# A change to a kernel

A Trainium2 kernel in raw Bass. Each change is traced through the code before it is run; then its result is given, and at the end why.

## The inputs

From the reference program:

~~~python
D_MODEL = 1024
BATCH = 1
SEQ = 128
DEPTH = 1
DEC_BATCH = 1
DEC_SEQ = 512
PAST_LEN = 128
GRID_W = 64
SSD_EXPAND = 2
SSD_D_INNER = SSD_EXPAND * D_MODEL
SSD_HEADDIM = 64
SSD_HEADS = SSD_D_INNER // SSD_HEADDIM
SSD_GROUPS = 8
D_STATE = 128
CONV_W = 5
CHUNK = 128
XBC_DIM = SSD_D_INNER + 2 * SSD_GROUPS * D_STATE
N_HEADS = 16
N_KV_HEADS = 4
HEAD_DIM = D_MODEL // N_HEADS
Q_BLOCK = 128
ROPE_THETA = 10000.0
N_KEYS = 128
N_EXPERTS = N_KEYS * N_KEYS
PEER_HEADS = 8
PEER_TOPK = 16
PEER_DQ = 256
TOK_BLOCK = 128
EPS = 1e-6
IN_SIZES = (SSD_D_INNER, XBC_DIM, SSD_HEADS, SSD_HEADS, N_HEADS * HEAD_DIM,
            N_KV_HEADS * HEAD_DIM, N_KV_HEADS * HEAD_DIM, D_MODEL, D_MODEL)
IN_DIM = SSD_D_INNER + XBC_DIM + 2 * SSD_HEADS + N_HEADS * HEAD_DIM + 2 * N_KV_HEADS * HEAD_DIM + 2 * D_MODEL
kernel_name = "hybrid_ssd_gqa_peer_diffusion_step"
~~~

The reference program's inputs, by name, type and shape:

~~~text
x_prompt: float32 [1, 128, 1024]
x_sample: float32 [1, 512, 1024]
cache_k: float32 [1, 1, 128, 4, 64]
cache_v: float32 [1, 1, 128, 4, 64]
state_ssm_fwd: float32 [1, 1, 32, 64, 128]
state_ssm_bwd: float32 [1, 1, 32, 64, 128]
c: float32 [1, 1024]
c_ctx: float32 [1024]
w_ada: float32 [1, 1024, 6144]
b_ada: float32 [1, 6144]
norm1_w: float32 [1, 1024]
norm2_w: float32 [1, 1024]
w_in: float32 [1, 1024, 9792]
conv_w: float32 [1, 5, 4096]
conv_b: float32 [1, 4096]
a_log_f: float32 [1, 32]
a_log_b: float32 [1, 32]
dt_bias_f: float32 [1, 32]
dt_bias_b: float32 [1, 32]
d_skip: float32 [1, 32]
ssd_norm_w: float32 [1, 2048]
w_ssd_out: float32 [1, 2048, 1024]
q_norm_w: float32 [1, 64]
k_norm_w: float32 [1, 64]
w_attn_out: float32 [1, 1024, 1024]
w_o: float32 [1, 1024, 1024]
w_pq: float32 [1, 1024, 2048]
peer_keys: float32 [1, 8, 2, 128, 128]
peer_u: float32 [1, 16384, 1024]
peer_v: float32 [1, 16384, 1024]
final_norm_w: float32 [1024]
~~~

## The kernel

This version passes the check below. Parts that the changes do not touch are left out, as marked.

~~~python
from contextlib import ExitStack
import concourse.bass as bass
from concourse import mybir
F32 = mybir.dt.float32
F32R = mybir.dt.float32r
U32 = mybir.dt.uint32
BF16 = mybir.dt.bfloat16
ALU = mybir.AluOpType
ACT = mybir.ActivationFunctionType
AX = mybir.AxisListType
P = 128
D = 1024
KD = D // P
T = 640
NT = T // P
# ... lines 16 to 18 left out
HEADS, HP, NS, GROUPS = 32, 64, 128, 8
# ... lines 20 to 23 left out
PH, TOPK, NKEYS = 8, 16, 128
SLOTS = PH * TOPK
NTS = 2
TS = NTS * P
TD = T - TS
NTD = NT - NTS
RING = 8
# ... lines 31 to 63 left out
        self.nc, self.K = nc, K
    def load(self, sp, n, slot):
        K = self.K
# ... lines 67 to 71 left out
        K = self.K
# ... lines 73 to 77 left out
        K = self.K
# ... lines 79 to 82 left out
        K = self.K
# ... lines 84 to 86 left out
        K = self.K
# ... lines 88 to 93 left out
def mm3(nc, out, lhs, rhs, first, last):
# ... lines 95 to 97 left out
    return nc.tensor.matmul(out, ll, rh, start=False, stop=last)
def phase_modulate(nc, K, ctx):
    S = Stream(nc, K)
    sem = K.phase_semaphores(ctx)
    sb = lambda n, s, d=F32: ctx.enter_context(nc.sbuf_tensor(n, s, d))
# ... lines 103 to 199 left out
    def _(dve):
# ... lines 201 to 216 left out
        for b in range(2):
            nc.vector.tensor_tensor(modc[:, 8 * b:8 * b + 8, :].rearrange("p (j h) c -> p j h c", h=2),
                                    ps_col[:, 2 * b:2 * b + 2, :].rearrange("p h (j x) -> p j h x", j=4)[:, :, :, 0:2],
                                    b_col[:, 8 * b:8 * b + 8].rearrange("p (j h) -> p j h", h=2).unsqueeze(3).to_broadcast([P, 4, 2, 2]),
# ... lines 221 to 234 left out
    K.x_turned, K.ada_taken, K.steps_split, K.steps_moved, K.lows_done = xT_done, ada_used, dtw_lo, dt_ev, hlo_done
    K.steps_mm, K.masks_made = dt_mm, iota_done
    @block.tensor
    def _(pe):
# ... lines 239 to 272 left out
        for kd in range(KD):
            pe.wait_ge(hlo_done, kd + 1)
            for lhs, rhs, first, last in ((dth, K.hT[0], kd == 0, False), (dth, K.hT[1], False, False), (dtl, K.hT[0], False, kd == KD - 1)):
                for h in range(2):
                    mm = nc.tensor.matmul(ps_dt[h][0:64, 0:TH], lhs[:, kd, :], rhs[:, kd, h * TH:(h + 1) * TH], start=first, stop=last)
# ... lines 278 to 284 left out
def phase_tokens(nc, K, ctx):
    S = Stream(nc, K)
    sem = K.phase_semaphores(ctx)
    sb = lambda n, s, d=F32: ctx.enter_context(nc.sbuf_tensor(n, s, d))
# ... lines 289 to 398 left out
    def _(pool):
# ... lines 400 to 403 left out
        for n, w in enumerate((wq, wk)):
            for f in range(2):
                part = w[:, :].rearrange("p (a f d) -> p a f d", a=2, f=2)[:, :, f, :].unsqueeze(1).to_broadcast([P, 4, 2, 16])
# ... lines 407 to 481 left out
    def _(dve):
        K.enter(dve)
        k = [0]
        def link(ins):
            k[0] += 1
            ins.then_inc(chain, 1)
            dve.wait_ge(chain, k[0])
        heads = lambda ap: ap.rearrange("p (h d) -> p h d", d=HD)
        def normed(i, t):
# ... lines 491 to 501 left out
            nc.vector.tensor_tensor(heads(x), heads(ps[t][:, 0:n * HD]), s.unsqueeze(2).to_broadcast([P, n, HD]),
# ... lines 503 to 507 left out
            if t == 0:
                full = w[:, :].unsqueeze(1).to_broadcast([P, n, HD])
# ... lines 510 to 521 left out
            tab = lambda f, j: rope[:, 0 if i < 2 else 1, f, j, t - 1].unsqueeze(1).to_broadcast([P, n, 2, 16])
            qo = (o[:, :] if i < 2 else kd[:, :, 0, :]).rearrange("p (h a f d) -> p h a f d" if i < 2 else "p h (a f d) -> p h a f d", a=2, f=2, d=16)
            for f, (j, op) in enumerate(((0, ALU.subtract), (1, ALU.add))):
                link(nc.vector.tensor_tensor(t1[:, 0:n], a, tab(0, j), ALU.mult))
                link(nc.vector.tensor_tensor(t2[:, 0:n], b, tab(1, 1 - j), ALU.mult))
                last = nc.vector.tensor_tensor(qo[:, :, :, f, :], t1[:, 0:n], t2[:, 0:n], op)
                if f == 0 or i == 2:
                    link(last)
                else:
                    last.then_inc(src_done, 1)
# ... lines 532 to 540 left out
        b3 = bias[:, :].unsqueeze(1).to_broadcast([P, NT, 64])
# ... lines 542 to 556 left out
        nc.vector.tensor_tensor(dtA[:, :, :], K.dt[:, :, :], nega[:, :].unsqueeze(1).to_broadcast([P, NT, 64]),
# ... lines 558 to 569 left out
        for i in range(PAIRS):
# ... lines 571 to 575 left out
            if i == 0:
                dve.wait_ge(small, 32)
                dve.wait_ge(tr_done, turn[COLS] + 1)
                for b in range(2):
                    nc.vector.tensor_tensor(modc[:, 8 * b:8 * b + 8, :].rearrange("p (j h) c -> p j h c", h=2),
                                            ps_t[turn[COLS] % 2][:, 2 * b:2 * b + 2, :].rearrange("p h (j x) -> p j h x", j=4)[:, :, :, 0:2],
                                            b_col[:, 24 + 8 * b:32 + 8 * b].rearrange("p (j h) -> p j h", h=2).unsqueeze(3).to_broadcast([P, 4, 2, 2]),
# ... lines 583 to 596 left out
    def _(pe):
        K.enter(pe)
        def rows(b):
# ... lines 600 to 662 left out
        def sums_by_head():
            pe.wait_ge(row_ev, 1)
            for c in range(NT):
                for d, tri in enumerate((K.tri_le, K.tri_ge)):
                    at, cols = 32 * d + 64 * (c // 4), slice(c % 4 * P, (c % 4 + 1) * P)
                    mm = nc.tensor.matmul(ps_row[at:at + 32, cols], dtA[:, c, 32 * d:32 * d + 32], tri[:, :], start=True, stop=True)
            mm.then_inc(sums_mm, 1)
        pe.wait_ge(row_zero, 1)
        rows(0)
# ... lines 672 to 676 left out
        rows(1)
# ... lines 678 to 681 left out
        rows(2)
        unit(4)
        unit(5)
        rows(3)
# ... lines 686 to 690 left out
def phase_attention(nc, K, ctx):
    S = Stream(nc, K)
    sem = K.phase_semaphores(ctx)
    sb = lambda n, s, d=F32: ctx.enter_context(nc.sbuf_tensor(n, s, d))
    SCALE = float(HD) ** -0.5
    STEPS = [(hp, qt) for hp in range(NH // 2) for qt in range(1, NT)]
# ... lines 697 to 699 left out
    J = len(STEPS)
# ... lines 701 to 710 left out
    nb = sb("a_nb", [P, J, 2, 2]); nmax = sb("a_nmax", [P, J, 2, 2]); sm = sb("a_sum", [P, J, 2, 2]); rc = sb("a_rc", [P, J, 2, 2])
# ... lines 712 to 746 left out
    def _(pe):
        def qk(j):
# ... lines 749 to 751 left out
            def score(e, at, n, q_tile, key):
                rows = slice(64 * e, 64 * e + 64)
                return nc.tensor.matmul(ps_s[:, e, at:at + n], K.QT[rows, hp, q_tile * P:(q_tile + 1) * P],
                                        K.KT[rows, hp // 2, key:key + n], start=True, stop=True)
# ... lines 756 to 774 left out
        def pv(i):
            hp, half = PARTS[i]
            kv = slice((hp // 2) * HD, (hp // 2 + 1) * HD)
            rows = [slice(64 * e, 64 * e + 64) for e in range(2)]
            pe.wait_ge(ptev, 2 * (4 * hp + 2 * half + 2))
            if half == 0:
                for e in range(2):
                    nc.tensor.matmul(ps_o[rows[e], 2 * P:3 * P], K.vals[:, 0, kv], PT0[:, e, :], start=True, stop=True)
            for kt in range(NT):
                for e in range(2):
                    mm = nc.tensor.matmul(ps_o[rows[e], 0:2 * P], K.vals[:, kt + 1, kv], PT[i % 2][:, e, kt, :],
# ... lines 786 to 820 left out
    def _(dve):
        K.enter(dve)
        dve.wait_ge(par_in, 32)
        def maxima(j):
            dve.wait_ge(sc_done, 2 * j + 2)
            ins = nc.vector.tensor_reduce(nmax[:, j, :, 0], scores, axis=AX.X, op=ALU.max, negate=True)
            if first(j):
                ins = nc.vector.tensor_reduce(nmax[:, j, :, 1], scores0, axis=AX.X, op=ALU.max, negate=True)
            ins.then_inc(mx_done, 1)
            dve.wait_ge(mx_done, j + 1)
            n = 2 if first(j) else 1
            nc.vector.tensor_scalar(nb[:, j, :, 0:n], nmax[:, j, :, 0:n], SCALE, None, ALU.mult).then_inc(nb_done, 1)
        def normalise(j, e):
# ... lines 834 to 837 left out
            ins = nc.vector.tensor_scalar(prob[j % 2][:, e, :], prob[j % 2][:, e, :], rc[:, j, e, 0:1], None, ALU.mult)
            if first(j):
                ins = nc.vector.tensor_scalar(prob0[:, e, :], prob0[:, e, :], rc[:, j, e, 1:2], None, ALU.mult)
            ins.then_inc(pn_done, 1)
        def output(i):
# ... lines 843 to 846 left out
            at = P + 2 * P * half
            nc.vector.tensor_copy(K.QT[:, hp, at:at + 2 * P], ps_o[:, 0:2 * P]).then_inc(oev, 1)
# ... lines 849 to 882 left out
        K.last_output = lambda dve: output(len(PARTS) - 1)
        K.last_convolution = last_convolution
        K.leave(dve)
    @block.scalar
    def _(act):
        K.enter(act)
        act.wait_ge(zero, 1)
        def exponentials(j, e):
# ... lines 891 to 893 left out
            ins = nc.scalar.activation(prob[j % 2][:, e, :], scores[:, e, :], ACT.Exp, bias=nb[:, j, e, 0:1], scale=SCALE,
                                       accum_out=sm[:, j, e, 0:1])
            if first(j):
                ins = nc.scalar.activation(prob0[:, e, :], scores0[:, e, :], ACT.Exp, bias=nb[:, j, e, 1:2], scale=SCALE,
                                           accum_out=sm[:, j, e, 1:2])
            ins.then_inc(exp_done, 1)
        def evacuate(j, e):
# ... lines 901 to 905 left out
            at = P * ((qt - 1) % 2)
            nc.scalar.activation(PT[i % 2][:, e, 0:4, at:at + P], ps_t[:, :, :], ACT.Copy)
            if first(j):
                nc.scalar.activation(PT0[:, e, :], first_turn, ACT.Copy)
            nc.scalar.activation(PT[i % 2][:, e, 4, at:at + P], last_turn, ACT.Copy).then_inc(ptev, 1)
# ... lines 911 to 935 left out
        K.last_silu = lambda act: silu(GROUPS - 1)
        K.leave(act)
    K.last_store, K.xc_out = (lambda sp: store_xc(sp, GROUPS - 1)), xc_out
    K.all_sums, K.outputs_copied = pv_done, oev
def phase_attn_out(nc, K, ctx):
    S = Stream(nc, K)
    sem = K.phase_semaphores(ctx)
    sb = lambda n, s, d=F32: ctx.enter_context(nc.sbuf_tensor(n, s, d))
# ... lines 944 to 1020 left out
    K.yb_evicted, K.yb_out = ev_done, out_done
def phase_ssd(nc, K, ctx):
    S = Stream(nc, K)
    sem = K.phase_semaphores(ctx)
    sb = lambda n, s, d=F32: ctx.enter_context(nc.sbuf_tensor(n, s, d))
    pb = lambda n, s: ctx.enter_context(nc.psum_tensor(n, s, F32))
    XW = HPG * HP
    STEPS = GROUPS * NT
# ... lines 1029 to 1058 left out
    def per_head(ap, n):
        return ap.unsqueeze(len(ap.shape)).to_broadcast(list(ap.shape) + [n])
    def decay(row, c, g):
        return K.decay[:, row, 4 * g + c * HEADS:4 * g + c * HEADS + HPG]
    PIECES = [(u, i) for u in range(N_ZG) for i in range(NT if u % 2 == 0 else 4)]
    def pieces_by(q):
        last = len(PIECES) - 4
        if q < 0:
            return 0
        return (q + 1) * last // STEPS if q < STEPS else last + min(4, q - STEPS)
# ... lines 1069 to 1085 left out
    def _(sp):
# ... lines 1087 to 1123 left out
        for q in range(SLOTQ + 1):
# ... lines 1125 to 1130 left out
            if q >= 1:
# ... lines 1132 to 1134 left out
                if f is not None:
# ... lines 1136 to 1146 left out
    def _(pool):
        K.enter(pool)
        pool.wait_ge(par_in, 16)
        def carry(g, n):
# ... lines 1151 to 1154 left out
            pool.wait_ge(st_done, NT * g + (ORDER.index(c) + 1))
# ... lines 1156 to 1170 left out
        def mask(b):
            rows = sums[b % 2][:, :, :, :]
            pool.wait_ge(sums_in[b % 2], 16 * (b // 2 + 1))
            nc.gpsimd.tensor_tensor(rows, rows, outside[:, :, :].unsqueeze(2).to_broadcast([P, 2, HPG, P]), ALU.add).then_inc(masked, 1)
# ... lines 1175 to 1178 left out
        for q in range(SLOTQ):
# ... lines 1180 to 1185 left out
            if b is not None:
# ... lines 1187 to 1192 left out
    def _(pe):
# ... lines 1194 to 1230 left out
        def piece(u, i):
# ... lines 1232 to 1243 left out
            else:
# ... lines 1245 to 1249 left out
                for k in range(4 * half, 4 * half + 4):
                    for lhs, rhs, first, last in ((wh, K.hT[0], k == 0, False), (wh, K.hT[1], False, False),
                                                  (wl, K.hT[0], False, k == KD - 1)):
                        for h in range(2):
                            mm = nc.tensor.matmul(ps_g[:, h, 0:TH], lhs[:, k, cols], rhs[:, k, h * TH:(h + 1) * TH],
                                                  start=first, stop=last)
                if half:
                    mm.then_inc(g_mm, 1)
        for q in range(SLOTQ):
# ... lines 1259 to 1268 left out
            if f is not None:
                outputs(f)
            if b is not None:
                scores(b)
            if a is not None:
# ... lines 1274 to 1278 left out
    def _(act):
# ... lines 1280 to 1297 left out
        def exps(b):
# ... lines 1299 to 1303 left out
            for d, out in enumerate((M[b % 2], B[b % 2])):
                for h in range(HPG):
                    at = c * HEADS + 4 * g + h
                    nc.scalar.activation(out[:, h, :], sums[b % 2][:, d, h, :], ACT.Exp,
                                         bias=K.offsets[:, d, at:at + 1]).then_inc(E_done, 1)
# ... lines 1309 to 1338 left out
        for q in range(SLOTQ + 1):
            a, b, f = ssd_steps(q)
            todo = pieces_of(q) if q < SLOTQ else []
            if b is not None:
# ... lines 1343 to 1345 left out
            if ssd_steps(q - 1)[2] is not None:
# ... lines 1347 to 1349 left out
            if a is not None:
# ... lines 1351 to 1357 left out
    def _(dve):
        K.enter(dve)
        def weighted(a):
# ... lines 1361 to 1364 left out
            for d, row in ((0, 1), (1, 4)):
                ins = nc.vector.tensor_tensor(heads(xs[a % 2][:, d, :]), heads(xb[g % 2][:, c, 0:XW]), per_head(decay(row, c, g), HP),
                                              ALU.mult)
            ins.then_inc(xs_done, 1)
        def mix(b):
# ... lines 1370 to 1374 left out
            nc.vector.tensor_tensor(m, m, ps_sc.unsqueeze(1).to_broadcast([P, HPG, P]), ALU.mult).then_inc(M_done, 1)
        def finish(f):
# ... lines 1377 to 1382 left out
            if c:
                at = 4 * g + c * HEADS
                nc.vector.tensor_tensor(t3[:, :, :].rearrange("p a (h d) -> p a h d", h=HPG),
                                        ps_so[:, :, :].rearrange("p a (h d) -> p a h d", h=HPG),
                                        per_head(K.decay[:, 0:4:3, at:at + HPG], HP), ALU.mult).then_inc(t3_done, 1)
# ... lines 1388 to 1398 left out
        for q in range(SLOTQ + 1):
# ... lines 1400 to 1402 left out
            if f is not None:
                finish(f)
            if a is not None:
                weighted(a)
            if b is not None:
# ... lines 1408 to 1411 left out
def phase_ssd_out(nc, K, ctx):
    S = Stream(nc, K)
    sem = K.phase_semaphores(ctx)
    sb = lambda n, s, d=F32: ctx.enter_context(nc.sbuf_tensor(n, s, d))
# ... lines 1416 to 1419 left out
    K.merged_hi_last = sb("o_mhl", [P, 2, T], F32R)
# ... lines 1421 to 1426 left out
    K.merged_hi = sb("o_mh", [P, 6, T], F32R)
    ps = [[ctx.enter_context(nc.psum_tensor(f"o_ps{s}{i}", [P, 512], F32)) for i in range(4)] for s in range(2)]
    diag = mb[1][:, 0, :].rearrange("p (t c) -> p t c", t=NT)
    HALF = (slice(0, 3), slice(3, NT))
# ... lines 1431 to 1446 left out
    def _(sp):
        K.enter(sp)
        def rows(g):
# ... lines 1450 to 1456 left out
        rows(0)
        sp.dma_start(wc[:, :], K.ssd_norm_w).then_inc(w_in, 16)
        rows(1)
        rows(2)
        S.load(sp, U_SO + 3, 1)
        for g in range(3, GROUPS):
            rows(g)
# ... lines 1464 to 1475 left out
    def _(pe):
# ... lines 1477 to 1487 left out
        def transposes(k):
# ... lines 1489 to 1494 left out
            for b in range(2):
                for t in range(HALF[b].start, HALF[b].stop):
                    at = (t - HALF[b].start) * P
                    mm = nc.tensor.transpose(tr_bank(k, b)[:, at:at + P], y[g % 3][:, t, (k % 2) * P:(k % 2 + 1) * P], K.ident[:, :])
# ... lines 1499 to 1535 left out
    def _(pool):
        K.enter(pool)
        pool.wait_ge(row_done, 2)
        for c in range(4):
            pool.wait_ge(sig_done, 2 * c + 2)
            nc.gpsimd.tensor_tensor(ga[c % 2][:, :, :], ga[c % 2][:, :, :], rrow[:, :].unsqueeze(1).to_broadcast([P, 2, T]),
# ... lines 1542 to 1626 left out
    K.all_products, K.merged_split = mm_done, ml
def phase_mix_out(nc, K, ctx):
    S = Stream(nc, K)
    sem = K.phase_semaphores(ctx)
    sb = lambda n, s, d=F32: ctx.enter_context(nc.sbuf_tensor(n, s, d))
# ... lines 1632 to 1640 left out
    hf = lambda t: hfS[t] if t < NTS else K.h32[:, :, (t - NTS) * P:(t - NTS + 1) * P]
# ... lines 1642 to 1715 left out
        K.last_transposes = lambda pe: transposes(NT - 1)
# ... lines 1717 to 1805 left out
        split(0)
        normed(3)
        residual(1, 4)
        split(1)
        normed(4)
        split(2)
        split(3)
        split(4)
        K.leave(dve)
    K.rows_scaled, K.rows_split, K.rows_out = scaled, hl, x_out
def phase_route(nc, K, ctx):
    S = Stream(nc, K)
    sem = K.phase_semaphores(ctx)
    sb = lambda n, s, d=F32: ctx.enter_context(nc.sbuf_tensor(n, s, d))
    LOW = -3.0e38
# ... lines 1821 to 1835 stand in the diff
    BLOCKS = [(0, 1, 3, 8), (24, 4, 4, 4), (40, 8, 8, 1), (48, 0, 1, 16)]
    ps_S = ctx.enter_context(nc.psum_tensor("r_psS", [P, 2, TS], F32))
    ps_D = [ctx.enter_context(nc.psum_tensor(f"r_psD{m}", [P, TD], F32)) for m in range(2)]
    ps = [ps_S[:, 0, :], ps_D[0][:, :], ps_S[:, 1, :], ps_D[1][:, :]]
    ps_k = [ctx.enter_context(nc.psum_tensor(f"r_pk{i}", [P, 2, 2, NKEYS], F32)) for i in range(3)]
    ps_u = [ctx.enter_context(nc.psum_tensor(f"r_pu{m}", [P, TD], F32)) for m in range(2)]
    ps_t = ps_u[1][:, :].rearrange("p (r c) -> p r c", r=3)
    HALVES = 2 * len(EARLY)
    HELD = (1, 2, 2, 2, 2, 2, 2, 2)
    behind_queries = lambda h: range(sum(HELD[:h]), sum(HELD[:h]) + min(h, 1))
    behind_scores = lambda h: range(sum(HELD[:h]) + min(h, 1), sum(HELD[:h + 1]))
    LATE = range(sum(HELD), HALVES)
    low = K.merged_lo[:, :, :].rearrange("p k t -> p (k t)")
    uh, ul = ([low[:, (2 * r + m) * KD * P:(2 * r + m + 1) * KD * P].rearrange("p (k c) -> p k c", k=KD) for m in range(2)] for r in range(2))
    uh_done = sem("r_uh_done"); um_done = sem("r_um_done"); ul_in = [sem("r_ul_in0"), sem("r_ul_in1")]
    ur = [sb(f"r_ur{m}", [P, KD, P]) for m in range(2)]
    ua = [sb(f"r_ua{m}", [P, TD]) for m in range(2)]
    u_in = [sem("r_u_in0"), sem("r_u_in1")]; u_mm = sem("r_u_mm"); u_ev = sem("r_u_ev"); a_out = [sem("r_a_out0"), sem("r_a_out1")]
    k_in = sem("r_k_in"); mm_done = sem("r_mm"); q_done = sem("r_q_done"); sc_mm = sem("r_sc_mm"); sc_done = sem("r_sc_done")
    x_eq = sem("r_x_eq"); x_mul = sem("r_x_mul"); x_sum = sem("r_x_sum"); x_done = sem("r_x_done")
# ... lines 1856 to 1861 stand in the diff
    @block.sync
    def _(sp):
        K.enter(sp)
        sp.dma_start(keys[:, :, :], K.keys_t).then_inc(k_in, 16)
        for i in range(2):
            load_early(sp, i)
        S.load(sp, U_PQ + 3, (U_PQ + 3) % 2)
        for n in range(U_PQ + 4, U_PQ + 3 + PH):
            sp.wait_ge(K.w_hi_done, n - 1)
            sp.dma_start(K.raw[n % 2][:, :], K.w_stream[n]).then_inc(K.w_loaded[n % 2], 16)
        K.leave(sp)
    @block.gpsimd
    def _(pool):
        K.enter(pool)
        def early_lo(i):
            m = i % 2
            pool.wait_ge(um_done, i + 1)
            nc.gpsimd.dma_start(ul[m].rearrange("p k c -> p (k c)"), K.u_early[i // 2, m], accum_op=ALU.add).then_inc(ul_in[m], 16)
        for i in range(2):
            early_lo(i)
        def lows(h):
            for i in behind_queries(h):
                if i + 2 < HALVES:
                    early_lo(i + 2)
            S.add_raw(pool, h + (U_PQ + 2), h % 2)
# ... lines 1887 to 1895 stand in the diff
            nc.gpsimd.tensor_tensor(found, found, fr[:, :, :, :, :].rearrange("p c t e k -> p (c t) (e k)"), ALU.mult).then_inc(x_mul, 1)
            pool.wait_ge(x_mul, h + 1)
            for i, n in enumerate((8 * TOPK, 4 * TOPK, 2 * TOPK)):
                nc.gpsimd.tensor_tensor(found[:, :, 0:n], found[:, :, 0:n], found[:, :, n:2 * n], ALU.add).then_inc(x_sum, 1)
                pool.wait_ge(x_sum, 3 * h + i + 1)
            pair = found.rearrange("p (c t) n -> p c t n", c=2)
# ... lines 1902 to 1907 stand in the diff
        K.clear_previous(pool)
        K.leave(pool)
    @block.tensor
    def _(pe):
        K.enter(pe)
        def queries(h, s):
            if h < 2:
                S.ready(pe, h + U_PQ)
            else:
                S.ready_added(pe, h + U_PQ)
            if not (isinstance(h, int) and h == 0):
                pe.wait_ge(q_done, 4 * h)
            wh, wl = (w[s][:, :].rearrange("p (k c) -> p k c", k=KD) for w in (K.whi, K.wlo))
            def product(m, sides):
                cols = slice(m * P, (m + 1) * P)
                for k in range(KD):
                    for lhs, r, first, last in ((wh, 0, k == 0, False), (wh, 1, False, False), (wl, 0, False, k == KD - 1)):
                        for side in sides:
                            mm = nc.tensor.matmul(ps[2 * m + side], lhs[:, k, cols], (K.h2S, K.h2D)[side][r][:, k, :], start=first, stop=last)
# ... lines 1927 to 1955 left out
        for h in range(PH):
# ... lines 1957 to 1966 left out
        pe.wait_ge(x_done, LOOKED_UP)
        pe.wait_ge(slot_done, PH)
# ... lines 1969 to 1977 left out
    def _(act):
        K.enter(act)
        def copies(h, s):
            act.wait_ge(mm_done, h + 1)
            act.sem_inc(K.hilo_free, 1)
            if not (isinstance(h, int) and h < 2):
                act.wait_ge(sc_mm, h - 1)
            for m in range(2):
                for a in range(2):
                    nc.scalar.activation(q[s][:, m, PART[a]], ps[2 * m + a], ACT.Copy).then_inc(q_done, 1)
        def score_copies(h, s):
            act.wait_ge(sc_mm, h + 1)
            if not (isinstance(h, int) and h < 2):
                act.wait_ge(top_done, h - 1)
            for b in range(3):
                n = 2 if b < 2 else 1
# ... lines 1994 to 2001 stand in the diff
            act.wait_ge(sub_done, h + 1)
            nc.scalar.activation(be[:, :, :], bs[:, :, :], ACT.Exp).then_inc(be_done, 1)
        def early_hi(i):
            m = i % 2
            act.wait_ge(u_in[m], 16 * (i // 2 + 1))
            if i >= 2:
                act.wait_ge(u_mm, i - 1)
            nc.scalar.activation(uh[m], ur[m][:, :, :], ACT.Copy).then_inc(uh_done, 1)
            act.wait_ge(uh_done, i + 1)
            nc.scalar.activation(ul[m], uh[m].bitcast(F32), ACT.Copy, scale=-1.0).then_inc(um_done, 1)
        def early_gelu(i):
            m = i % 2
            act.wait_ge(u_mm, i + 1)
            if i + 2 < HALVES:
# ... lines 2016 to 2022 left out
        early_hi(0)
        early_hi(1)
        for h in range(PH):
            copies(h, h % 2)
            for i in behind_queries(h):
                early_gelu(i)
                if i + 2 < HALVES:
                    early_hi(i + 2)
            score_copies(h, h % 2)
            S.hi(act, h + (U_PQ + 2), h % 2)
            S.minus_hi(act, h + (U_PQ + 2), h % 2)
            for i in behind_scores(h):
                early_gelu(i)
                if i + 2 < HALVES:
# ... lines 2037 to 2043 stand in the diff
        gate_exp(PH - 1)
        for m in range(2):
            act.wait_ge(a_out[m], 16 * len(EARLY))
        for t in range(NTD):
            act.wait_ge(tr_done, t + 1)
            nc.scalar.activation(K.slotsT[:, :, t * P:(t + 1) * P], ps_t[:, :, :], ACT.Copy).then_inc(ev_done, 1)
        K.leave(act)
    @block.vector
    def _(dve):
        K.enter(dve)
        done = [0]
        def stage(instructions):
            for ins in instructions:
# ... lines 2057 to 2082 stand in the diff
                   nc.vector.tensor_scalar(ki[:, 1], ki[:, 2], 2, None, ALU.logical_shift_right)])
            stage([nc.vector.tensor_copy(kf[:, :, :], ki[:, :, :, :].rearrange("p c t k -> p c (t k)"))])
            stage([nc.vector.tensor_scalar(ka[:, 0], kf[:, 0], 3.0, None, ALU.min),
                   nc.vector.tensor_scalar(ka[:, 1], kf[:, 1], 10.0, 6.0, ALU.min, ALU.max),
                   nc.vector.tensor_scalar(ka[:, 2], kf[:, 2], 48.0, 40.0, ALU.min, ALU.max)])
            stage([nc.vector.tensor_tensor(kp[:, 0], ka[:, 1], ka[:, 2], ALU.add),
                   nc.vector.scalar_tensor_tensor(kp[:, 1], ka[:, 1], 4.0, ka[:, 2], ALU.mult, ALU.add)])
            kcf = kc[:, :, :, :].rearrange("p c t k -> p c (t k)")
            stage([nc.vector.tensor_tensor(kcf[:, 0], kp[:, 0], ka[:, 0], ALU.add),
                   nc.vector.scalar_tensor_tensor(kp[:, 1], ka[:, 0], 8.0, kp[:, 1], ALU.mult, ALU.add)])
# ... lines 2093 to 2100 stand in the diff
        def look_up(h):
# ... lines 2102 to 2107 stand in the diff
                stage([nc.vector.tensor_tensor(found[:, :, 0:n], found[:, :, 0:n], found[:, :, n:2 * n], ALU.add)])
            pair = found.rearrange("p (c t) n -> p c t n", c=2)
            stage([nc.vector.tensor_tensor(slots[:, 0:2, :, slot], pair[:, :, :, 0:TOPK], pair[:, :, :, TOPK:2 * TOPK], ALU.add)])
        def weights(h):
            slot = slice(TOPK * h, TOPK * (h + 1))
            dve.wait_ge(be_done, h + 1)
            stage([nc.vector.tensor_reduce(sm[:, :], be[:, :, :], axis=AX.X, op=ALU.add)])
            stage([nc.vector.reciprocal(sm[:, :], sm[:, :])])
            nc.vector.tensor_tensor(slots[:, 2, :, slot], be[:, :, :], sm[:, :].unsqueeze(2).to_broadcast([P, NT, TOPK]),
                                    ALU.mult).then_inc(slot_done, 1)
            dve.wait_ge(slot_done, h + 1)
        S.lo(dve, U_PQ + 1, 1)
        dve.wait_ge(K.rows_out, 16 * NT)
        stage([nc.vector.tensor_copy(name[:, 0, 0:1], K.iota[:, 61:62]),
# ... lines 2122 to 2131 stand in the diff
G_PAIRED = 5
def phase_gates(nc, K, ctx):
    sem = K.phase_semaphores(ctx)
    sb = lambda n, s, d=F32: ctx.enter_context(nc.sbuf_tensor(n, s, d))
    TB, Q, HOT = 64, 8, 3
    STEPS, BLOCKS = TB // Q, TD // TB
    ALL = TD // Q
    hots = [sb("e_hot", [P, Q, P])] + [v.rearrange("p (q c) -> p q c", q=Q) for v in
            [K.ysum[:, i, :] for i in range(2)] + [K.h32[:, :, :].rearrange("p k t -> p (k t)")[:, i * D:(i + 1) * D] for i in range(3)]]
    oj, oi = hots[0:HOT], hots[HOT:2 * HOT]
    identr = sb("e_identr", [P, P], F32R)
    stage = [sb(f"e_st{i}", [P, P, TB]) for i in range(2)]
    ps_h = [ctx.enter_context(nc.psum_tensor(f"e_ph{i}", [P, 4, P], F32)) for i in range(2)]
    ps = [[ctx.enter_context(nc.psum_tensor(f"e_ps{u}{i}", [P, Q // 2, P], F32)) for i in range(2)] for u in range(2)]
    ps_iota = ctx.enter_context(nc.psum_tensor("e_iota", [P, P], F32))
# ... lines 2147 to 2149 left out
    K.ae_in = sem("p_ae_in"); K.ve_in = [sem("p_ve_in0"), sem("p_ve_in1")]
    K.gate_products, K.gates_copied, K.rows_copied, K.last_gates = mm_done, ev_done, row_done, stage[(BLOCKS - 1) % 2]
    block = K.block
    @block.sync
    def _(sp):
# ... lines 2155 to 2161 left out
        for b in range(G_PAIRED):
            sp.wait_ge(ev_done, 2 * STEPS * (b + 1))
            rows = K.g_pairs[:, :, b].rearrange("n j i t -> j n (i t)")
            sp.dma_start(rows, stage[b % 2][:, :, :].rearrange("p (n i) t -> p n (i t)", i=2)).then_inc(out[b % 2], 16)
        K.leave(sp)
    @block.vector
    def _(dve):
# ... lines 2169 to 2171 left out
        iota = ps_iota[:, :].unsqueeze(1).to_broadcast([P, Q, P])
        for g in range(ALL):
# ... lines 2174 to 2176 left out
            key = lambda r: K.slotsT[:, r, Q * g:Q * (g + 1)].unsqueeze(2).to_broadcast([P, Q, P])
# ... lines 2178 to 2181 left out
    def _(pool):
        K.enter(pool)
        for g in range(ALL):
            pool.wait_ge(hot_done, 2 * g + 1)
            nc.gpsimd.tensor_tensor(oi[g % HOT][:, :, :], oi[g % HOT][:, :, :],
                                    K.slotsT[:, 2, Q * g:Q * (g + 1)].unsqueeze(2).to_broadcast([P, Q, P]), ALU.mult).then_inc(weighted, 1)
# ... lines 2188 to 2190 left out
    def _(pe):
        K.enter(pe)
        def rows(t):
# ... lines 2194 to 2201 left out
        for g in range(ALL):
            if g < NTS:
                rows(g)
# ... lines 2205 to 2215 left out
    def _(act):
        K.enter(act)
        nc.scalar.activation(identr[:, :], K.ident[:, :], ACT.Copy).then_inc(id_done, 1)
        for g in range(ALL):
# ... lines 2220 to 2226 left out
            for h in range(2):
                act.wait_ge(mm_done, 2 * g + h + 1)
                at = Q * i + Q // 2 * h
                nc.scalar.activation(stage[b % 2][:, :, at:at + Q // 2].rearrange("p i t -> p t i"),
                                     ps[g % 2][h][:, :, :], ACT.Copy).then_inc(ev_done, 1)
        K.leave(act)
def phase_experts(nc, K, ctx):
    sem = K.phase_semaphores(ctx)
    sb = lambda n, s, d=F32: ctx.enter_context(nc.sbuf_tensor(n, s, d))
    TB = 64
    CYCLE, LEAD = 6, 4
    PART = (0, 3, 6, 8, 10, 12)
    R = N_PLAIN
    early_of = lambda r: ((r - LEAD) // CYCLE, (r - LEAD) % CYCLE) if LEAD <= r < R - LEAD else None
    COUNT = [4 if early_of(r) is None else (5, 5, 5, 4, 5, 4)[early_of(r)[1]] for r in range(R)]
    FIRST = [sum(COUNT[:r]) for r in range(R)]
# ... lines 2243 to 2246 left out
    G = [sb(f"p_g{i}", [P, TD // TB, 2, TB]) for i in range(2)]
# ... lines 2248 to 2363 left out
    def _(pe):
# ... lines 2365 to 2378 left out
        def output(r):
# ... lines 2380 to 2382 left out
            first, last = r == 0, r == R - 1
# ... lines 2384 to 2386 left out
            for o, (t, d) in enumerate(OUTS):
                tc, dc = slice(t * P, (t + 1) * P), slice(d * 512, (d + 1) * 512)
                for c in range(2):
                    nc.tensor.matmul(ps_y[o][:, :], Wh[s][:, c, tc], vh[:, c, dc], start=first and c == 0, stop=False)
                    nc.tensor.matmul(ps_y[o][:, :], Wh[s][:, c, tc], vl[:, c, dc], start=False, stop=False)
                    mm = nc.tensor.matmul(ps_y[o][:, :], Wl[s][:, c, tc], vh[:, c, dc], start=False, stop=last and c == 1)
                if last and o in (1, 3):
# ... lines 2394 to 2414 left out
    def _(act):
# ... lines 2416 to 2431 left out
        def slot_gelu(r, part):
            at = 8 * (r % 2)
            a, b = (0, COUNT[r] - 2) if part == 0 else (COUNT[r] - 2, COUNT[r])
            act.wait_ge(dot_done, FIRST[r] + b)
            nc.scalar.activation(sg[:, at + a:at + b], sa[:, at + a:at + b], ACT.Gelu_apprx_tanh).then_inc(sg_done, 1)
# ... lines 2437 to 2463 left out
    def _(dve):
# ... lines 2465 to 2473 left out
        def gated(n, a):
            dve.wait_ge(g_in[n % 2], 32 * (n // 2 + 1))
            for c in range(2):
                rows = a[:, c, :].rearrange("p (b t) -> p b t", t=TB)
                ins = nc.vector.tensor_tensor(rows, rows, G[n % 2][:, :, c, :], ALU.mult)
            ins.then_inc(w_done, 1)
# ... lines 2480 to 2490 left out
        def dot(r, j):
            k = FIRST[r] + j
            b, t, at = k % RING, k // SLOTS, 8 * (r % 2) + j
            dve.wait_ge(K.gathered[b], 16 * (k // RING + 1))
            nc.vector.tensor_tensor_reduce(uv[:, b, 0:D], uv[:, b, 0:D], K.hrow[:, t, :], 1.0, 0.0, ALU.mult, ALU.add,
                                           sa[:, at:at + 1]).then_inc(dot_done, 1)
        def slot_weight(r, part):
            a, b = (0, COUNT[r] - 2) if part == 0 else (COUNT[r] - 2, COUNT[r])
            at, k = 8 * (r % 2), FIRST[r] + a
            dve.wait_ge(sg_done, 2 * r + part + 1)
            nc.vector.tensor_tensor(sw[:, at + a:at + b], sg[:, at + a:at + b],
                                    K.sgate[:, k // SLOTS, k % SLOTS:k % SLOTS + b - a], ALU.mult).then_inc(sw_done, 1)
            dve.wait_ge(sw_done, 2 * r + part + 1)
        def take(r, j):
            k = FIRST[r] + j
            b, t, at = k % RING, k // SLOTS, 8 * (r % 2) + j
            if k:
                dve.wait_ge(v_done, k)
            nc.vector.scalar_tensor_tensor(ys[:, t, :], uv[:, b, D:2 * D], sw[:, at:at + 1], ys[:, t, :], ALU.mult, ALU.add).then_inc(v_done, 1)
# ... lines 2510 to 2582 left out
def run_phase(nc, K, phase, begins=True, ends=True):
    if begins:
        K.new_ctx, K.new_sems, K.phases_left = ExitStack(), [], K.phases_run
        K.phases_run += 1
    phases_left, sem_ctx, sems = K.phases_left, K.new_ctx, K.new_sems
    def phase_semaphores(ctx):
        def sem(name):
            sems.append(sem_ctx.enter_context(nc.semaphore(name)))
            return sems[-1]
        return sem
    def clear_previous(pool):
        if begins:
            for s in K.previous_sems:
                pool.sem_clear(s)
    def enter(engine):
        if begins and phases_left:
            engine.wait_ge(K.left, 5 * phases_left)
    def leave(engine):
        if ends:
# ... lines 2602 to 2608 stand in the diff
def build(nc, K):
    ctx = ExitStack()
    with ctx:
        sb = lambda n, s, d=F32: ctx.enter_context(nc.sbuf_tensor(n, s, d))
        sem = lambda n: ctx.enter_context(nc.semaphore(n))
        K.raw = [sb(f"w_raw{i}", [P, 8 * UC]) for i in range(2)]
        K.whi = [sb(f"w_hi{i}", [P, 8 * UC], F32R) for i in range(2)]
        K.wlo = [sb(f"w_lo{i}", [P, 8 * UC], F32R) for i in range(2)]
        K.w_loaded = [sem("w_loaded0"), sem("w_loaded1")]
        K.previous_ctx, K.previous_sems = ExitStack(), []
        K.left, K.phases_run = sem("phases_left"), 0
        K.block = ctx.enter_context(nc.Block())
        K.w_hi_done, K.w_lo_done, K.hilo_free = (sem(n) for n in ("w_hi_done", "w_lo_done", "hilo_free"))
        K.w_minus_done, K.w_added = sem("w_minus_done"), [sem("w_added0"), sem("w_added1")]
        K.ident, K.ones, K.iota = sb("ident", [P, P]), sb("ones", [P, P]), sb("iota", [P, P])
        K.tri_le, K.tri_gt, K.tri_ge, K.tri_lt = (sb(n, [P, P]) for n in ("tri_le", "tri_gt", "tri_ge", "tri_lt"))
        K.mul1, K.add1, K.mul2, K.add2 = (sb(n, [P, KD, 2]) for n in ("mul1", "add1", "mul2", "add2"))
        K.silu_c = sb("silu_c", [P, KD, 2])
        K.ssq = sb("ssd_ssq", [P, NT, GROUPS])
        K.dt, K.offsets = sb("dt", [P, NT, 64]), sb("offsets", [P, 2, NT * HEADS])
        K.decay = sb("decay", [P, 6, NT * HEADS])
# ... lines 2630 to 2645 left out
        K.so_free = sem("so_free")
        with ExitStack() as m:
            K.merged = m.enter_context(nc.sbuf_tensor("merged", [P, KD, T], F32))
        K.merged_lo = sb("merged_lo", [P, KD, T], F32R)
# ... lines 2650 to 2652 left out
        K.h2D = [sb(f"h2D{i}", [P, KD, TD], F32R) for i in range(2)]
        flat = K.merged[:, :, :].rearrange("p k t -> p (k t)")
        K.hrow, K.ysum = (flat[:, i * NTS * D:(i + 1) * NTS * D].rearrange("p (t d) -> p t d", t=NTS) for i in range(2))
        K.sidx, K.sgate = (flat[:, 4 * D + i * NTS * SLOTS:4 * D + (i + 1) * NTS * SLOTS].bitcast(d).rearrange("p (t s) -> p t s", t=NTS)
                           for i, d in enumerate((U32, F32)))
        K.g_out = [sem("g_out0"), sem("g_out1")]
        K.gathered = [sem(f"gathered{b}") for b in range(RING)]
        with ExitStack() as s:
            v_at = nc.sbuf_base
            K.h2S = [s.enter_context(nc.sbuf_tensor(f"h2S{i}", [P, KD, TS], F32R)) for i in range(2)]
            K.h32 = s.enter_context(nc.sbuf_tensor("h32", [P, KD, TD], F32))
# ... lines 2664 to 2666 left out
            K.hidden_early = nc.alloc_sbuf_tensor_at("p_ae", [P, 2, TD], F32, offset=nc.sbuf_base + 9 * 4 * P + 16 * 4 * D)
            run_phase(nc, K, phase_route, begins=False)
            run_phase(nc, K, phase_gates, ends=False)
        run_phase(nc, K, phase_experts, begins=False)
# ... lines 2671 to 2674 left out
def kernel(**inputs):
# ... lines 2676 to 2683 left out
    at = pack_units(a["w_attn_out"][0])
# ... lines 2685 to 2694 left out
    stream = np.concatenate([tok, ssd, at, zg, so, pack_units(a["w_o"][0]), pack_units(a["w_pq"][0]), exp])
# ... lines 2696 to 2721 left out
    K = Shared()
# ... lines 2723 to 2730 left out
        setattr(K, name, nc.dram_tensor(name, shape, F32, kind="Internal").ap())
# ... lines 2732 to 2737 left out
~~~

## The check

Each version is built for the chip and then run in the instruction-level simulator with its race detector on. The run must end, and the outputs must be finite and agree with the reference within bounds. A version can fail by a data race, a semaphore race, a deadlock, NaN or inf, wrong values, a read of memory that it has not written, or a refusal by the build. The simulator fills memory that was never written with NaN and refuses most reads of bytes that still belong to an earlier tile.

## Change 1, to the kernel above

~~~diff
--- before.py
+++ after.py
@@ -1821,15 +1821,18 @@
     keys = sb("r_keys", [P, 2 * PH, NKEYS])
     q = [sb(f"r_q{i}", [P, 2, T]) for i in range(2)]
     sc = [sb(f"r_sc{i}", [P, NT, 2, NKEYS]) for i in range(2)]
-    v16 = sb("r_v16", [P, NT, 2, TOPK]); i16 = sb("r_i16", [P, NT, 2, TOPK], U32); f16 = sb("r_f16", [P, NT, 2, TOPK], BF16)
+    v16s = [sb(f"r_v16{i}", [P, NT, 2, TOPK]) for i in range(2)]; i16 = sb("r_i16", [P, NT, 2, TOPK], U32); f16 = sb("r_f16", [P, NT, 2, TOPK], BF16)
     NC = 64
-    cand = sb("r_cand", [P, NT, NC])
+    cands = [sb(f"r_cand{i}", [P, NT, NC]) for i in range(2)]; cand_done = sem("r_cand_done")
     bv = sb("r_bv", [P, NT, TOPK])
     ki = sb("r_ki", [P, 3, NT, TOPK], U32); kf = sb("r_kf", [P, 3, NT * TOPK])
     ka = sb("r_ka", [P, 3, NT * TOPK]); kp = sb("r_kp", [P, 2, NT * TOPK]); kc = sb("r_kc", [P, 2, NT, TOPK], BF16)
     name = sb("r_name", [P, 2, TOPK]); names = sb("r_names", [P, 2, TOPK, TOPK], BF16)
-    eq = sb("r_eq", [P, 2, NT, TOPK, TOPK], BF16)
-    fr = sb("r_fr", [P, 2, NT, TOPK, TOPK], BF16); f_done = sem("r_f_done"); fr_done = sem("r_fr_done"); bs = sb("r_bs", [P, NT, TOPK]); be = sb("r_be", [P, NT, TOPK])
+    spare = K.h32[:, :, :].rearrange("p k t -> p (k t)")
+    pairs = 2 * NT * TOPK * TOPK // 2
+    in_spare = lambda i: spare[:, i * pairs:(i + 1) * pairs].bitcast(BF16).rearrange("p (c t e k) -> p c t e k", c=2, t=NT, e=TOPK)
+    eqs = [sb("r_eq", [P, 2, NT, TOPK, TOPK], BF16)[:, :, :, :, :], in_spare(0)]
+    frs = [sb("r_fr", [P, 2, NT, TOPK, TOPK], BF16)[:, :, :, :, :], in_spare(1)]; f_done = sem("r_f_done"); fr_done = sem("r_fr_done"); bs = sb("r_bs", [P, NT, TOPK]); be = sb("r_be", [P, NT, TOPK])
     sm = sb("r_sm", [P, NT])
     slots = sb("r_slots", [P, 3, NT, SLOTS])
     PART = (slice(0, TS), slice(TS, T))
@@ -1856,6 +1859,13 @@
     LOOKED_UP = PH - 1; named = sem("r_named")
     chain = sem("r_chain"); top_done = sem("r_top"); sub_done = sem("r_sub"); be_done = sem("r_be_done"); slot_done = sem("r_slot")
     tr_done = sem("r_tr"); ev_done = sem("r_ev")
+    def candidates(engine, h):
+        v16, cand = v16s[h % 2], cands[h % 2]
+        for at, a0, na, nb in BLOCKS:
+            ins = engine.tensor_tensor(cand[:, :, at:at + na * nb].rearrange("p t (a b) -> p t a b", a=na),
+                                       v16[:, :, 0, a0:a0 + na].unsqueeze(3).to_broadcast([P, NT, na, nb]),
+                                       v16[:, :, 1, 0:nb].unsqueeze(2).to_broadcast([P, NT, na, nb]), ALU.add)
+        ins.then_inc(cand_done, 1)
     def load_early(queue, i):
         queue.dma_start(ur[i % 2][:, :, :].rearrange("p k c -> p (k c)"), K.u_early[i // 2, i % 2]).then_inc(u_in[i % 2], 16)
     block = K.block
@@ -1887,9 +1897,13 @@
             for i in behind_scores(h):
                 if i + 2 < HALVES:
                     early_lo(i + 2)
-        lows(0)
-        for h in range(LOOKED_UP):
-            lows(h + 1)
+        def pairs_added(h):
+            pool.wait_ge(top_done, h + 1)
+            if h >= 2:
+                pool.wait_ge(sub_done, h - 1)
+            candidates(nc.gpsimd, h)
+        def look_up(h):
+            eq, fr = eqs[h % 2], frs[h % 2]
             pool.wait_ge(x_eq, 2 * h + 2)
             pool.wait_ge(fr_done, 2 * h + 2)
             found = eq[:, :, :, :, :].rearrange("p c t e k -> p (c t) (e k)")
@@ -1902,6 +1916,13 @@
             nc.gpsimd.tensor_tensor(slots[:, 0:2, :, TOPK * h:TOPK * (h + 1)], pair[:, :, :, 0:TOPK], pair[:, :, :, TOPK:2 * TOPK],
                                     ALU.add).then_inc(x_done, 1)
             pool.wait_ge(x_done, h + 1)
+        lows(0)
+        for h in range(LOOKED_UP):
+            lows(h + 1)
+            pairs_added(h)
+            if h:
+                look_up(h - 1)
+        look_up(LOOKED_UP - 1)
         for s in range(2):
             pool.wait_ge(K.w_added[s], 16 * PH // 2)
         pool.sem_inc(K.w_lo_done, PH)
@@ -1994,8 +2015,9 @@
                 nc.scalar.activation(sc[s][:, 2 * b:2 * b + n, :, :], ps_k[b][:, 0:n, :, :], ACT.Copy).then_inc(sc_done, 1)
         def replicas(h):
             act.wait_ge(f_done, h + 1)
-            if h:
-                act.wait_ge(x_mul, h)
+            if h >= 2:
+                act.wait_ge(x_mul, h - 1)
+            fr = frs[h % 2]
             for c in range(2):
                 nc.scalar.activation(fr[:, c, :, :, :], f16[:, :, c, :].unsqueeze(3).to_broadcast([P, NT, TOPK, TOPK]), ACT.Copy).then_inc(fr_done, 1)
         def gate_exp(h):
@@ -2037,7 +2059,9 @@
                     early_hi(i + 2)
             if h:
                 replicas(h - 1)
-                gate_exp(h - 1)
+            if h >= 2:
+                gate_exp(h - 2)
+        gate_exp(PH - 2)
         for i in LATE:
             early_gelu(i)
         replicas(PH - 1)
@@ -2057,26 +2081,30 @@
                 done[0] += 1
                 ins.then_inc(chain, 1)
             dve.wait_ge(chain, done[0])
-        def top16(rows):
+        def top16(rows, found=None):
             stage(nc.vector.max(best[:, 0:8], values) for values, best, _ in rows)
             stage(nc.vector.max_index(index[:, 0:8], best[:, 0:8], values) for values, best, index in rows)
             stage(nc.vector.match_replace(out=values, in_to_replace=best[:, 0:8], in_values=values, imm_value=LOW)
                   for values, best, _ in rows)
             stage(nc.vector.max(best[:, 8:16], values) for values, best, _ in rows)
-            stage(nc.vector.max_index(index[:, 8:16], best[:, 8:16], values) for values, best, index in rows)
+            last = [nc.vector.max_index(index[:, 8:16], best[:, 8:16], values) for values, best, index in rows]
+            if found is None:
+                stage(last)
+            else:
+                last[-1].then_inc(found, 1)
         def search(h, s):
             dve.wait_ge(sc_done, 3 * h + 3)
-            top16([(sc[s][:, t, c, :], v16[:, t, c, :], i16[:, t, c, :]) for t in range(NT) for c in range(2)])
-            for at, a0, na, nb in BLOCKS:
-                ins = nc.vector.tensor_tensor(cand[:, :, at:at + na * nb].rearrange("p t (a b) -> p t a b", a=na),
-                                              v16[:, :, 0, a0:a0 + na].unsqueeze(3).to_broadcast([P, NT, na, nb]),
-                                              v16[:, :, 1, 0:nb].unsqueeze(2).to_broadcast([P, NT, na, nb]), ALU.add)
-            ins.then_inc(top_done, 1)
+            v16 = v16s[s]
+            top16([(sc[s][:, t, c, :], v16[:, t, c, :], i16[:, t, c, :]) for t in range(NT) for c in range(2)], top_done)
+            dve.wait_ge(top_done, h + 1)
+            if h:
+                dve.wait_ge(fr_done, 2 * h)
+            nc.vector.tensor_copy(f16[:, :, :, :], i16[:, :, :, :]).then_inc(f_done, 1)
+        def choose(h):
+            cand, eq = cands[h % 2], eqs[h % 2]
             if h:
                 weights(h - 1)
-                dve.wait_ge(fr_done, 2 * h)
-            nc.vector.tensor_copy(f16[:, :, :, :], i16[:, :, :, :]).then_inc(f_done, 1)
-            dve.wait_ge(top_done, h + 1)
+            dve.wait_ge(cand_done, h + 1)
             top16([(cand[:, t], bv[:, t, :], ki[:, 2, t, :]) for t in range(NT)])
             nc.vector.tensor_tensor(bs[:, :, :], bv[:, :, :], bv[:, :, 0:1].to_broadcast([P, NT, TOPK]), ALU.subtract).then_inc(sub_done, 1)
             stage([nc.vector.tensor_scalar(ki[:, 0], ki[:, 2], 3, None, ALU.logical_shift_right),
@@ -2093,8 +2121,8 @@
             stage([nc.vector.tensor_tensor(kcf[:, 1], kp[:, 1], kf[:, 2], ALU.subtract)])
             if h == 0:
                 dve.wait_ge(named, 1)
-            if h:
-                dve.wait_ge(x_done, h)
+            if h >= 2:
+                dve.wait_ge(x_done, h - 1)
             for c in range(2):
                 nc.vector.tensor_tensor(eq[:, c, :, :, :], kc[:, c, :, :].unsqueeze(2).to_broadcast([P, NT, TOPK, TOPK]),
                                         names[:, c, :, :].unsqueeze(1).to_broadcast([P, NT, TOPK, TOPK]), ALU.is_equal).then_inc(x_eq, 1)
@@ -2102,6 +2130,7 @@
             slot = slice(TOPK * h, TOPK * (h + 1))
             dve.wait_ge(x_eq, 2 * h + 2)
             dve.wait_ge(fr_done, 2 * h + 2)
+            eq, fr = eqs[h % 2], frs[h % 2]
             found = eq[:, :, :, :, :].rearrange("p c t e k -> p (c t) (e k)")
             stage([nc.vector.tensor_tensor(found, found, fr[:, :, :, :, :].rearrange("p c t e k -> p (c t) (e k)"), ALU.mult)])
             for n in (8 * TOPK, 4 * TOPK, 2 * TOPK):
@@ -2122,10 +2151,17 @@
                nc.vector.tensor_copy(name[:, 0, 1:TOPK], K.iota[:, 46:61]),
                nc.vector.tensor_scalar(name[:, 1, :], K.iota[:, 0:TOPK], -1.0, 64.0, ALU.mult, ALU.add)])
         nc.vector.tensor_copy(names[:, :, :, :], name[:, :, :].unsqueeze(3).to_broadcast([P, 2, TOPK, TOPK])).then_inc(named, 1)
-        for h in range(PH):
+        for h in range(PH - 1):
             search(h, h % 2)
+            if h:
+                choose(h - 1)
+        choose(PH - 2)
+        search(PH - 1, (PH - 1) % 2)
+        candidates(nc.vector, PH - 1)
+        choose(PH - 1)
         look_up(PH - 1)
         weights(PH - 1)
+        dve.wait_ge(x_done, LOOKED_UP)
         nc.vector.scalar_tensor_tensor(K.sidx[:, :, :], slots[:, 0, 0:NTS, :], float(NKEYS), slots[:, 1, 0:NTS, :], ALU.mult, ALU.add).then_inc(chain, 1)
         nc.vector.tensor_copy(K.sgate[:, :, :], slots[:, 2, 0:NTS, :]).then_inc(chain, 1)
         K.leave(dve)
@@ -2602,7 +2638,7 @@
             engine.drain().then_inc(K.left, 1)
     K.phase_semaphores, K.clear_previous, K.enter, K.leave = phase_semaphores, clear_previous, enter, leave
     with ExitStack() as ctx:
-        phase(nc, K, ctx); print("SB", phase, nc.sbuf_base)
+        phase(nc, K, ctx)
     if ends:
         K.previous_ctx.close()
         K.previous_ctx, K.previous_sems = K.new_ctx, K.new_sems
~~~

### Trace

1. Hunks in order.
 - Allocations: `v16` and `cand` become pairs `v16s`, `cands`; `cand_done` is new; `eqs[1]` and `frs[1]` become bf16 views of `K.h32`.
 - `candidates(engine, h)` holds the four BLOCKS adds and increments `cand_done`.
 - Pool: `pairs_added` is new; `look_up` is a function running one head later.
 - ACT: `replicas` waits `x_mul` one lower and picks `frs[h % 2]`; `gate_exp` slips one head.
 - DVE: `top16` gains `found`; `search` splits into `search` and `choose`; `x_done` is waited one lower.
 - DVE main loop is reordered, with a final `x_done` wait.
 - A print goes.

2. Space and shapes. One more v16 is 5·2·16·4 = 640 bytes and one more cand is 5·64·4 = 1280, so growth is 1920 bytes per partition. The total cannot be formed from the printed lines. `K.h32` has 8·384 = 3072 words. `pairs` is 2·5·16·16/2 = 1280, so the views cover words 0–1279 and 1280–2559: inside the tensor, disjoint, 2560 bf16 each, matching c·t·e·k = 2·5·16·16.

3. Is `K.h32` still live when the views are first written? Phase route has `begins=False`, so it overlaps mix_out, where `hf(t)` for t ≥ 2 is `K.h32`. The printed DVE order ends `split(4)` before `K.leave(dve)`, so DVE's own uses precede route. First writes are ACT's `replicas(1)` and DVE's `choose(1)`. By then `queries` has read `K.h2D` and scores of heads 0 and 1 have come back through `sc_done`, so the split products of h32 exist. The body of `split` and the PE wait on `rows_split` are left out. Printed route operands are `K.h2S`/`K.h2D`, not h32. `phase_gates` reuses h32 as `hots`, but begins afresh and waits `K.left`. No printed reader is hit.

4. Does `found` on only the last of ten `max_index` cover the others? The Trainium skill gives VectorE a strict FIFO queue, and the last update follows completion of that instruction. `dve.wait_ge(top_done, h + 1)` then precedes `tensor_copy(f16, i16)`. That wait is also needed because the skill warns that consecutive DVE ops do not make read-after-write safe. `done[0]` is untouched by `found`, and `chain` is not incremented there either, so the counts agree.

5. `v16s` reuse. `search(2)` overwrites slot 0, read by Pool `candidates(0)`. Before it, `choose(0)` ran in trip 1 and waited `cand_done` 1. Middle: `search(5)` comes after `choose(3)`, which waited `cand_done` 4, the increment of `candidates(3)`. Last: `search(7)` follows `choose(5)` (6) and `choose(6)` (7). Covered.

6. `cands` reuse. Pool `pairs_added(2)` waits `sub_done` 1, from `choose(0)`, whose subtract comes after the last `match_replace` and `max_index` on cand 0. For h = 6 it waits 5, from `choose(4)`. BLOCKS cover columns 0–23, 24–39, 40–47, 48–63: all 64 written. Only the fourth Pool add increments `cand_done`. The skill calls each Q7 strict FIFO and has an instruction complete when all eight cores are done, so the fourth completion stands behind the earlier shares; the adds do not read each other. Operands are SBUF fp32 with three free dims, as in Pool's printed `mask`, so no PSUM reaches GpSimd.

7. Two engines increment `cand_done`: Pool seven times, DVE once for h = 7. DVE waits 7 in `choose(6)` before issuing `candidates(nc.vector, 7)`, then waits 8. No wait can be met by the wrong increment. That call reads `v16s[1]` after `top_done` 8 was waited.

8. `eq` and `fr` reuse. `choose(2)` writes `eqs[0]` after `x_done` 1, the end of Pool `look_up(0)`; `choose(7)` waits 6, the end of `look_up(5)`, also slot 1. `replicas(2)` waits `x_mul` 1, the multiply of `look_up(0)` that read `frs[0]`; `replicas(7)` waits 6. Correct parity in each case. The single `f16` is guarded by `fr_done` 2h in `search(h)`, covering `replicas(h-1)`.

9. `bs` and `be` remain single. `choose(h)` begins with `weights(h-1)`, which waits `be_done` h, so `gate_exp(h-1)` has read `bs` before the new subtract. `gate_exp(h)` waits `sub_done` h+1, posted after `weights(h-1)` finished with `be`. `score_copies(h)` waits `top_done` h−1, now posted by the last `max_index`, which is also the last read of `sc`.

10. Can the shifted stages lock? Trip h of DVE: `search(h)` needs `sc_done` 3h+3 and `fr_done` 2h, both from ACT trip h, whose `replicas(h-1)` needs `f_done` h (already posted) and `x_mul` h−2. That is Pool `look_up(h-3)`, in Pool trip h−2, after `lows(h-1)` and `pairs_added(h-2)`, which need `top_done` h−1 and earlier heads. Then `choose(h-1)` needs `cand_done` h: Pool trip h−1, behind `lows(h)`, whose ACT work (`minus_hi`, `early_hi`) precedes `replicas(h-1)`. It also needs `be_done` h−1: `gate_exp(h-2)` in ACT trip h, on `sub_done` h−1 from the previous trip. Start: DVE trip 0 does only `search(0)`; trip 1 does `search(1)`, `choose(0)` with no `weights`.

11. End. `choose(6)` needs `be_done` 6, from `gate_exp(5)` in ACT trip 7, and `cand_done` 7 behind `lows(7)`; ACT trip 7 needs only `top_done` 6, `f_done` 7 and `x_mul` 5 here. `gate_exp(PH - 2)` needs `sub_done` 7 from `choose(6)`. `search(7)` needs `sc_done` 24 and `fr_done` 14, both trip 7. `replicas(7)` needs `f_done` 8, posted before `choose(7)` starts. `choose(7)` needs `be_done` 7 = `gate_exp(6)`. DVE `look_up(7)` waits `fr_done` 16; `gate_exp(7)` follows on `sub_done` 8. Had `choose(6)` come after `search(7)`, nothing extra would be required, so the tail has slack.

12. Was a wait lost by removing `x_done` h from the search? `choose(7)` now reaches only 6, yet `sidx` reads slots of head 6. The new `dve.wait_ge(x_done, LOOKED_UP)` waits 7, ahead of that read. PE already waits `x_done` LOOKED_UP and `slot_done` PH; DVE's head 7 slots precede the eighth `slot_done`.

13. Names: `v16`, `cand`, `eq`, `fr` are bound locally in every printed user. PE's omitted lines cannot be checked for them.

14. Weighing. No printed line leaves a buffer or count open. The riskiest new access is the write into `K.h32`, closed by `queries` consuming `K.h2D` first, its scores coming back through `sc_done`; the unseen remainder is SBUF headroom for 1920 bytes. The forecast is that the version passes.

Verdict before the run: it passes the check (chance of passing: 82 in 100).

### Result

The version passed the check. It also gave the right result on a Trainium2 chip.

## Why change 1 passed

A near version failed with a data race:

~~~text
RaceCondition: Single-core race (core 0)
READ(r_slots) without proper synchronization with prior op WRITE(r_slots) which is Pool instruction #292, but this READ is only synchronized with Pool instructions through #287.
Prior Instruction I-14057 :  PL TensorTensor wait:S[r_x_sum]>=21 out=[dt.float32@r_slots_set+96:[[1920, 128], [128, 10], [1, 16]]] in=[dt.bfloat16@r_eq_set:[[2560, 128], [256, 10], [1, 16]], dt.bfloat16@r_eq_set+16:[[2560, 128], [256, 10], [1, 16]]] op=AluOpType.add  update:S[r_x_done]++1
[cut]
~~~

From that version to this one:

~~~diff
--- before.py
+++ after.py
@@ -2162,4 +2162,5 @@
         look_up(PH - 1)
         weights(PH - 1)
+        dve.wait_ge(x_done, LOOKED_UP)
         nc.vector.scalar_tensor_tensor(K.sidx[:, :, :], slots[:, 0, 0:NTS, :], float(NKEYS), slots[:, 1, 0:NTS, :], ALU.mult, ALU.add).then_inc(chain, 1)
         nc.vector.tensor_copy(K.sgate[:, :, :], slots[:, 2, 0:NTS, :]).then_inc(chain, 1)
~~~

The place most easily broken is the `slots` read at the end of DVE's stream. The old search waited `dve.wait_ge(x_done, h)`, so at h = 7 it waited 7: Pool's look-up of head 6 had finished before `sidx` was formed. With two `eq` buffers that wait becomes `x_done` h − 1. That suffices for reusing `eqs[1]` (`look_up(5)` used it), but it covers only heads 0 to 5.

The near version's message names the pair. Pool #292 waits `r_x_sum` >= 21, which is 3·6 + 3, and writes `r_slots` at +96 = 16·6: the last add of `look_up(6)`. The read was synchronized only through #287. A look-up has five Pool instructions (a multiply, three halving adds, the last add), so #287 ends `look_up(5)`, matching `x_done` 6.

The differing line, `dve.wait_ge(x_done, LOOKED_UP)`, waits 7 before the `sidx` read. PE's own wait on `x_done` does not help DVE. The deciding rule is from the code and message: a relaxed reuse wait must be restored for the later reader of the results where nothing else orders that reader after them. The Trainium skill adds that engines synchronize only through semaphores.

The trace in hindsight. The forecast was right. Step 12 decided it: "`choose(7)` now reaches only 6", and the new wait reaches 7 ahead of `sidx`; the near version's message confirms it.

Step 11 is false in "ACT trip 7 needs only `top_done` 6, `f_done` 7 and `x_mul` 5": that trip also runs `gate_exp(5)`, which waits `sub_done` 6. It is posted by `choose(5)` in DVE trip 6, so no lock follows.

Step 3 rested partly on left-out lines for the last use of `K.h32`, and step 2 could not total the space; the pass settles both for the build and simulator, and the right result on the chip agrees.

To carry over. When a second buffer lets a reuse wait drop by one, list everything else the old wait ordered, especially a final read of the other engine's results after the loop, and check that a wait for the full count still precedes it.
